# A change to a kernel

A Trainium2 kernel in Tile. Each change is traced through the code before it is run; then its result is given, and at the end why.

## The reference

~~~python
import jax, jax.numpy as jnp
from jax import lax
import numpy as np
D_MODEL = 1024
BATCH = 1
SEQ = 1024
DEPTH = 1
DEC_BATCH = 1
DEC_SEQ = 32
PAST_LEN = 512
CHUNK = 64
C_CONV = D_MODEL // 2
CONV_WIDTH = 31
N_HEADS = 8
HEAD_DIM = 64
D_ATTN = N_HEADS * HEAD_DIM
D_FF = 4 * D_MODEL
Q_BLOCK = 128
LN_EPS = 1e-5
ATTN_SCALE = HEAD_DIM ** -0.5
NEG_INF = -1e30
DN_ALPHA = (2 * DEPTH) ** 0.25
DN_BETA = (8 * DEPTH) ** -0.25
OFF_GLU = 0
OFF_Q = OFF_GLU + 2 * C_CONV
OFF_K = OFF_Q + D_ATTN
OFF_V = OFF_K + D_ATTN
OFF_F = OFF_V + D_ATTN
OFF_G = OFF_F + N_HEADS
D_IN = OFF_G + 2 * D_MODEL
kernel_name = "conformer_conv_fox_gated_hybrid_step"
def _layer_norm(x, g, b):
    xf = x.astype(jnp.float32)
    mu = jnp.mean(xf, axis=-1, keepdims=True)
    var = jnp.mean(jnp.square(xf - mu), axis=-1, keepdims=True)
    y = (xf - mu) * lax.rsqrt(var + LN_EPS) * g.astype(jnp.float32) + b.astype(jnp.float32)
    return y.astype(x.dtype)
def _in_proj(x, w_in, b_f):
    bsz, t, _ = x.shape
    p = jnp.einsum('btd,de->bte', x, w_in)
    u = p[..., OFF_GLU:OFF_GLU + C_CONV] * jax.nn.sigmoid(p[..., OFF_GLU + C_CONV:OFF_Q])
    q = p[..., OFF_Q:OFF_K].reshape(bsz, t, N_HEADS, HEAD_DIM)
    k = p[..., OFF_K:OFF_V].reshape(bsz, t, N_HEADS, HEAD_DIM)
    v = p[..., OFF_V:OFF_F].reshape(bsz, t, N_HEADS, HEAD_DIM)
    logf = jax.nn.log_sigmoid(p[..., OFF_F:OFF_G].astype(jnp.float32) + b_f.astype(jnp.float32))
    g_conv = jax.nn.sigmoid(p[..., OFF_G:OFF_G + D_MODEL])
    g_attn = jax.nn.sigmoid(p[..., OFF_G + D_MODEL:D_IN])
    return u, q, k, v, logf, g_conv, g_attn
def _conv_branch(u_ext, w_dw, b_dw, ln_g, ln_b, w_out):
    y = lax.conv_general_dilated(
        u_ext, w_dw[:, None, :].astype(u_ext.dtype), window_strides=(1,), padding='VALID',
        dimension_numbers=('NWC', 'WIO', 'NWC'), feature_group_count=C_CONV)
    y = jax.nn.silu(_layer_norm(y + b_dw, ln_g, ln_b))
    return jnp.einsum('btc,cd->btd', y, w_out)
def _fox_attend(q, k, v, cq, ck, q_pos, k_pos):
    s = jnp.einsum('bqhd,bkhd->bhqk', q, k).astype(jnp.float32) * ATTN_SCALE
    bias = jnp.swapaxes(cq, 1, 2)[:, :, :, None] - jnp.swapaxes(ck, 1, 2)[:, :, None, :]
    mask = k_pos[None, :] <= q_pos[:, None]
    s = jnp.where(mask, s + bias, NEG_INF)
    p = jax.nn.softmax(s, axis=-1)
    return jnp.einsum('bhqk,bkhd->bqhd', p.astype(v.dtype), v)
def _fox_prompt(q, k, v, logf):
    bsz, t = q.shape[:2]
    c = jnp.cumsum(logf, axis=1)
    k_pos = jnp.arange(t)
    def block(i):
        start = i * Q_BLOCK
        qb = lax.dynamic_slice_in_dim(q, start, Q_BLOCK, axis=1)
        cb = lax.dynamic_slice_in_dim(c, start, Q_BLOCK, axis=1)
        return _fox_attend(qb, k, v, cb, c, start + jnp.arange(Q_BLOCK), k_pos)
    o = lax.map(block, jnp.arange(t // Q_BLOCK))
    return jnp.moveaxis(o, 0, 1).reshape(bsz, t, D_ATTN)
def _fox_sample(q, k, v, logf, cache_k, cache_v, cache_logf):
    bsz, t = q.shape[:2]
    past = cache_k.shape[1]
    k_all = jnp.concatenate([cache_k, k], axis=1)
    v_all = jnp.concatenate([cache_v, v], axis=1)
    c = jnp.cumsum(jnp.concatenate([cache_logf.astype(jnp.float32), logf], axis=1), axis=1)
    o = _fox_attend(q, k_all, v_all, c[:, past:], c, past + jnp.arange(t), jnp.arange(past + t))
    return o.reshape(bsz, t, D_ATTN)
def _tail(x, y_conv, o_attn, g_conv, g_attn, w_attn_out, w_o, ln1_g, ln1_b, w_up, w_down, ln2_g, ln2_b):
    y_attn = jnp.einsum('bte,ed->btd', o_attn, w_attn_out)
    mix = jnp.einsum('btd,de->bte', g_conv * y_conv + g_attn * y_attn, w_o)
    x1 = _layer_norm(DN_ALPHA * x + mix, ln1_g, ln1_b)
    h = jnp.square(jax.nn.relu(jnp.einsum('btd,df->btf', x1, w_up)))
    return _layer_norm(DN_ALPHA * x1 + jnp.einsum('btf,fd->btd', h, w_down), ln2_g, ln2_b)
def setup_inputs(seed: int = 0) -> dict:
    key = jax.random.key(seed)
    ks = jax.random.split(key, 24)
    f32 = jnp.float32
    def nrm(k, shape, scale):
        return jax.random.normal(k, shape, f32) * scale
    return {
        "x_prompt": nrm(ks[0], (BATCH, SEQ, D_MODEL), 1.0),
        "x_sample": nrm(ks[1], (DEC_BATCH, DEC_SEQ, D_MODEL), 1.0),
        "cache_conv": nrm(ks[2], (DEPTH, DEC_BATCH, CONV_WIDTH - 1, C_CONV), 0.5),
        "cache_k": nrm(ks[3], (DEPTH, DEC_BATCH, PAST_LEN, N_HEADS, HEAD_DIM), 1.0),
        "cache_v": nrm(ks[4], (DEPTH, DEC_BATCH, PAST_LEN, N_HEADS, HEAD_DIM), 1.0),
        "cache_logf": jax.nn.log_sigmoid(3.0 + nrm(ks[5], (DEPTH, DEC_BATCH, PAST_LEN, N_HEADS), 1.0)),
        "w_in": nrm(ks[6], (DEPTH, D_MODEL, D_IN), D_MODEL ** -0.5),
        "b_f": 3.0 + nrm(ks[7], (DEPTH, N_HEADS), 0.5),
        "w_dw": nrm(ks[8], (DEPTH, CONV_WIDTH, C_CONV), CONV_WIDTH ** -0.5),
        "b_dw": nrm(ks[9], (DEPTH, C_CONV), 0.02),
        "ln_conv_g": 1.0 + nrm(ks[10], (DEPTH, C_CONV), 0.02),
        "ln_conv_b": nrm(ks[11], (DEPTH, C_CONV), 0.02),
        "w_conv_out": nrm(ks[12], (DEPTH, C_CONV, D_MODEL), C_CONV ** -0.5),
        "w_attn_out": nrm(ks[13], (DEPTH, D_ATTN, D_MODEL), D_ATTN ** -0.5),
        "w_o": nrm(ks[14], (DEPTH, D_MODEL, D_MODEL), DN_BETA * D_MODEL ** -0.5),
        "ln1_g": 1.0 + nrm(ks[15], (DEPTH, D_MODEL), 0.02),
        "ln1_b": nrm(ks[16], (DEPTH, D_MODEL), 0.02),
        "w_up": nrm(ks[17], (DEPTH, D_MODEL, D_FF), D_MODEL ** -0.5),
        "w_down": nrm(ks[18], (DEPTH, D_FF, D_MODEL), DN_BETA * D_FF ** -0.5),
        "ln2_g": 1.0 + nrm(ks[19], (DEPTH, D_MODEL), 0.02),
        "ln2_b": nrm(ks[20], (DEPTH, D_MODEL), 0.02),
    }
def reference(x_prompt, x_sample, cache_conv, cache_k, cache_v, cache_logf,
              w_in, b_f, w_dw, b_dw, ln_conv_g, ln_conv_b, w_conv_out, w_attn_out, w_o,
              ln1_g, ln1_b, w_up, w_down, ln2_g, ln2_b):
    xp, xs = x_prompt, x_sample
    conv_p, k_p, v_p, lf_p = [], [], [], []
    conv_s, k_s, v_s, lf_s = [], [], [], []
    hist = CONV_WIDTH - 1
    for l in range(DEPTH):
        u, q, k, v, logf, gc, ga = _in_proj(xp, w_in[l], b_f[l])
        u_ext = jnp.pad(u, ((0, 0), (hist, 0), (0, 0)))
        y_conv = _conv_branch(u_ext, w_dw[l], b_dw[l], ln_conv_g[l], ln_conv_b[l], w_conv_out[l])
        o_attn = _fox_prompt(q, k, v, logf)
        xp = _tail(xp, y_conv, o_attn, gc, ga, w_attn_out[l], w_o[l],
                   ln1_g[l], ln1_b[l], w_up[l], w_down[l], ln2_g[l], ln2_b[l])
        conv_p.append(u_ext[:, -hist:])
        k_p.append(k)
        v_p.append(v)
        lf_p.append(logf)
        u, q, k, v, logf, gc, ga = _in_proj(xs, w_in[l], b_f[l])
        u_ext = jnp.concatenate([cache_conv[l].astype(u.dtype), u], axis=1)
        y_conv = _conv_branch(u_ext, w_dw[l], b_dw[l], ln_conv_g[l], ln_conv_b[l], w_conv_out[l])
        o_attn = _fox_sample(q, k, v, logf, cache_k[l], cache_v[l], cache_logf[l])
        xs = _tail(xs, y_conv, o_attn, gc, ga, w_attn_out[l], w_o[l],
                   ln1_g[l], ln1_b[l], w_up[l], w_down[l], ln2_g[l], ln2_b[l])
        conv_s.append(u_ext[:, -hist:])
        k_s.append(k)
        v_s.append(v)
        lf_s.append(logf)
    return (xp, xs,
            jnp.stack(conv_p), jnp.stack(k_p), jnp.stack(v_p), jnp.stack(lf_p),
            jnp.stack(conv_s), jnp.stack(k_s), jnp.stack(v_s), jnp.stack(lf_s))
_drawn_inputs = setup_inputs
def setup_inputs(seed=0):
    import zlib
    import numpy as np
    out = dict(_drawn_inputs(seed))
    spreads = {}
    factors = {'cache_logf': 54.624,
     'b_dw': 8.0,
     'ln_conv_g': 23.718,
     'ln_conv_b': 24.564,
     'ln1_g': 2.745,
     'ln1_b': 2.741,
     'ln2_g': 8.194,
     'ln2_b': 8.374,
     'cache_k': 3.655}
    for name, (base, spread) in spreads.items():
        noise = np.random.default_rng([zlib.crc32(name.encode()), seed]).standard_normal(out[name].shape)
        drawn = base * np.exp(spread * noise) if base else spread * noise
        out[name] = __import__('jax').numpy.asarray(drawn.astype(out[name].dtype))
    for name, factor in factors.items():
        out[name] = (out[name] * factor).astype(out[name].dtype)
    return out
~~~

## The kernel

This version passes the check below. Parts that the changes do not touch are left out, as marked.

~~~python
from itertools import chain
from contextlib import ExitStack, contextmanager
import numpy as np
import concourse.bass as bass
from concourse import mybir
from concourse._compat import with_exitstack
F32 = mybir.dt.float32
F32R = mybir.dt.float32r
BF16 = mybir.dt.bfloat16
AF = mybir.ActivationFunctionType
ALU = mybir.AluOpType
AX = mybir.AxisListType
PSUM = bass.MemoryType.PSUM
P = 128
D = 1024
SEQ = 1024
DEC = 32
T = SEQ + DEC
NCH = 3
CH = T // NCH
# ... lines 21 to 26 left out
DH = 64
D_FF = 4096
EPS = 1e-5
ALPHA = 2.0 ** 0.25
BIG = 1e30
KD = D // P
# ... lines 33 to 37 left out
FB = 4
NFB = D_FF // P // FB
# ... lines 40 to 57 left out
RBIAS = 1000
KM = 3
PSUB = (0, 2)
SPOOL = (4, 5)
RSUB = (3, 4, 5, 6, 7)
RDVE = ((0, 1), (2,))
TAIL = (352, 352, 352)
CB = T // 4
NB = 4
GROUPS = ((0, 2), (1,), (3,))
ORDER = (0, 2, 1, 3)
NPL = 3
NLATE = 4
WO_AGAIN = (0, 6)
PAIRS = (*range(4, 15), 3, 15)
NKB = 6
NMARGIN = 2000.0
PRM = {}
NPRM = 0
for _name, _w in (("w_dw", NJ * WID), ("b_dw", NJ), ("lcg", NJ), ("lcb", NJ), ("l1g", KD),
                  ("l1b", KD), ("l2g", KD), ("l2b", KD), ("bf", H)):
    PRM[_name] = NPRM
    NPRM += _w
class Issue:
    def __init__(self, nc):
        self.nc = nc
        self.t = dict.fromkeys(("pe", "act", "dve", "pool", "dma"), 0.0)
        self.at, self.free, self.last = {}, {}, {}
# ... lines 86 to 88 left out
    def run(self, eng, cost, outs, ins):
# ... lines 90 to 99 left out
        for o in outs + ins:
            self.last[o.tensor.name] = max(e, self.last.get(o.tensor.name, 0.0))
    @staticmethod
    def key(ap):
        n = ap.tensor.name
        return (n, ap.offset) if n.startswith(("acc", "ys")) else n
# ... lines 106 to 116 left out
    def service(self):
        self.always()
        groups = set()
        for s in list(self.background):
            if s[2] in groups:
                continue
            while s[1] is not None and self.due(s[1]) <= self.t["pe"]:
                s[1] = next(s[0], None)
            if s[1] is None:
                self.background.remove(s)
            else:
                groups.add(s[2])
    def add(self, gen, group):
        s = [gen, ("pe", 0), group]
        self.background.append(s)
        return s
    def finish(self, last):
        for s in list(self.background):
            if last in self.background and s[2] == last[2]:
                while s[1] is not None:
# ... lines 137 to 142 left out
    def drain(self):
        while self.background:
            s = min(self.background, key=lambda s: max(self.due(s[1]), self.t["dve"] + SLACK))
            s[1] = next(s[0], None)
            if s[1] is None:
                self.background.remove(s)
    def pick(self, n, bias=0.0):
        pool, dve = (max(self.t[e], self.t["pe"] - 500) for e in ("pool", "dve"))
        return "pool" if pool + n * 1.97 + 150 + bias < dve + n * 1.01 + 80 else "dve"
    def step(self, force=False):
        while self.filler:
            f = self.filler[0]
            if f[1] is not None and not force and self.due(f[1]) > self.t["pe"]:
                return False
            more = next(f[0], False)
            if more is False:
                self.filler.pop(0)
# ... lines 160 to 164 left out
    def fill(self, *need):
        while self.due(need) > self.t["pe"] and self.quota >= 1 and self.step():
            self.quota -= 1
    @staticmethod
    def size(ap):
        n = 1
        for d in ap.shape[1:]:
# ... lines 172 to 176 left out
    def dma(self, out, in_, queue=None):
        self.run("dma", max(450, Issue.size(out) * out.shape[0] * 4 / 360), [out], [in_])
        out, in_ = (t.bitcast(F32) if t.dtype == F32R else t for t in (out, in_))
        (queue or self.nc.sync).dma_start(out, in_)
    def mm(self, ps, w, x, start, stop):
        n = self.size(ps)
        self.run("pe", 122 if n == CB else max(107, n / 2.36) if x.dtype != F32 else max(430, n * 1.71), [ps], [w, x])
# ... lines 184 to 187 left out
    def act(self, out, in_, func, bias=None, **kw):
        aps = [] if bias is None else [bias]
        self.run("act", self.size(in_) * 0.81 + (62 if self.psum(in_) else 103) + 93 * len(aps),
                 [out] + [v for k, v in kw.items() if k == "accum_out"], [in_] + aps)
        if bias is not None:
            kw["bias"] = bias
        self.nc.scalar.activation(out, in_, func, **kw)
# ... lines 195 to 197 left out
    def tt(self, out, a, b, op, eng="dve"):
        n = self.size(out)
        self.run(eng, n * 1.01 + 80 if eng == "dve" else n * 1.97 + 150, [out], [a, b])
        (self.nc.vector if eng == "dve" else self.nc.gpsimd).tensor_tensor(out, a, b, op)
# ... lines 202 to 204 left out
    def stt(self, out, a, s, b, op0, op1):
        self.run("dve", self.size(out) * 1.01 + 140, [out], [a, b])
        self.nc.vector.scalar_tensor_tensor(out, a, s, b, op0, op1)
# ... lines 208 to 210 left out
class Slots:
    def __init__(self, issue, pool):
        self.issue, self.pool, self.used = issue, pool, {}
    def tile(self, shape, dtype, name, tag=None, bufs=1):
        if tag is None:
            return self.pool.tile(shape, dtype, name=name)
        t = self.pool.tile(shape, dtype, name=name, tag=tag, bufs=bufs)
        used = self.used.setdefault(tag, [])
        used.append(t.tensor.name)
        if len(used) > bufs:
            self.issue.free[used[-1]] = self.issue.last.get(used[-1 - bufs], 0.0) + 60
        return t
def col(t, k):
    return t[:, k * P:(k + 1) * P]
def f32(t):
    return t.bitcast(F32)
@with_exitstack
def hybrid_layer(ctx: ExitStack, tc, io):
    nc = tc.nc
    I = Issue(nc)
    dma, mm, act, cp, tt, ts, stt = I.dma, I.mm, I.act, I.cp, I.tt, I.ts, I.stt
    ADD, SUB, MUL, MAX, MIN = ALU.add, ALU.subtract, ALU.mult, ALU.max, ALU.min
# ... lines 233 to 236 left out
    ctx.enter_context(tc.manual_schedule(engines={mybir.EngineType.PE, mybir.EngineType.DVE, mybir.EngineType.Activation, mybir.EngineType.Pool}))
    const = ctx.enter_context(pool("const"))
    ring = ctx.enter_context(pool("ring"))
    chunks = [slice(c * CH, (c + 1) * CH) for c in range(NCH)]
    qk_s = {n: tc.dram_tile([H * DH, T], F32, name=f"{n}_s") for n in ("qh", "ql", "kh", "kl")}
    v_s = tc.dram_tile([H, P, NT, P], F32, name="v_s")
    vn_s = tc.dram_tile([H, DEC, P], F32, name="vn_s")
    c_s = tc.dram_tile([4, P, P], F32, name="c_s")
    g_s = tc.dram_tile([16, P, T], F32, name="g_s")
# ... lines 246 to 252 stand in the diff
    eps = const.tile([P, 1], F32, name="eps")
    nc.gpsimd.memset(eps, EPS)
    tiny = const.tile([P, 1], F32, name="tiny")
    act(tiny, eps, AF.Sigmoid)
    def par(name, j):
        return prm[:, PRM[name] + j:PRM[name] + j + 1]
    plan = [io["w_in"][m] for j in range(NJ) for m in (NJ + j, j)]
    plan += [io["w_v"][half, g] for half in range(2) for g in range(2)]
    plan += [io["w_in"][m + j] for j in range(4) for m in (8, 12)]
    plan += [io["w_in"][16 + m] for m in range(16)]
    plan += [io["w_y"][m] for m in range(KD)]
    NWO = len(plan)
    plan += [io["w_o"][m] for m in range(KD)]
# ... lines 266 to 268 left out
    plan += [io["w_down"][fb, og] for og in range(4) for fb in range(NFB - NKB)]
    held = dict(raw=0, parts=0)
    kept = {NWO + m: lambda m=m: [row(7 + m + n, f"{x}_wo{m}") for n, x in enumerate(("whi", "wlo"))] for m in range(1, KD, 2)}
    class Weights:
# ... lines 273 to 275 left out
        def load(self):
            i = len(self.raw)
            held["raw"] += 1
            self.raw.append(ring.tile([P, RW // 2], F32, tag="raw", bufs=RAWB, name=f"raw{i}"))
            w = plan[i // 2]
            n = w.shape[1] // 2
            dma(self.raw[i][:, :n], w[:, i % 2 * n:(i % 2 + 1) * n])
        def split(self):
# ... lines 284 to 291 left out
            n = plan[i // 2].shape[1] // 2
            hi, lo = (t[:, i % 2 * n:(i % 2 + 1) * n] for t in self.parts[-1])
            raw = self.raw[i][:, :n]
            act(hi, raw, AF.Copy)
            tt(lo, raw, f32(hi), SUB, self.engine)
            held["raw"] -= 1
        def ahead(self):
            while len(self.raw) < 2 * self.limit and held["raw"] < RAWB:
                self.load()
            while self.halves < len(self.raw) and I.ready(self.raw[self.halves]) <= I.t["pe"] and \
# ... lines 302 to 305 left out
        def take(self):
            self.ahead()
            i = self.taken
            while self.halves < 2 * i + 2:
# ... lines 310 to 318 left out
    class Sums:
# ... lines 320 to 323 left out
                t = ring.tile([P, RW // 2], F32, tag="raw", bufs=RAWB, name=f"sraw{u}_{i}")[:, :512]
                dma(t, self.units[u][i])
                self.raw[u, i] = t
        def total(self, name, u, a, b, op):
            t = self.pool.tile([P, 512], F32, tag="sum", bufs=4, name=f"{name}_{u}")
            tt(t, a, b, op)
            self.sums[name, u] = t
        def step(self):
# ... lines 332 to 334 left out
            if u < len(self.units):
                raw = [self.raw.get((u, i)) for i in range(4)]
                if o == 2:
                    self.total("s1", u, raw[1], raw[3], ADD)
                    self.total("s2", u, self.sums["s1", u], raw[0], SUB)
                if o == 4:
                    self.total("s3", u, raw[0], raw[1], SUB)
                    self.load(u + 1, 0)
                    self.load(u + 1, 1)
                if o == 5:
                    self.total("s4", u, raw[2], self.sums["s2", u], SUB)
# ... lines 346 to 351 left out
                act(self.parts[n + 5][0], self.src[n + 5], AF.Copy)
            if n + 4 in self.parts:
                hi, lo = self.parts[n + 4]
                tt(lo, self.src[n + 4], f32(hi), SUB)
                if (n + 4) % 7 == 6:
                    self.load((n + 4) // 7 + 1, 3)
            return self.parts.pop(n, None)
    W = Weights()
    units = [[io["w_up"][2 * p + i][:, j * 512:j * 512 + 512] for j in range(2) for i in range(2)] for p in PAIRS]
    units += [[io["w_ds"][b, g, :, i, j, :] for j in range(2) for i in range(2)] for b in range(NKB) for g in range(2)]
    S = Sums(units)
    I.always = W.ahead
    def mm3(ps, terms, late=False, low=False):
# ... lines 365 to 370 left out
        for s, (_, i, j) in enumerate(order):
# ... lines 372 to 377 left out
        for _ in mm3(ps, terms, late):
            I.service()
    xp = ctx.enter_context(pool("x"))
    def row(i, name, dtype=F32R):
        return xp.tile([P, T], dtype, tag=f"x{i}", bufs=1, name=name)
    xh = [row(k, f"xh{k}") for k in range(KD)]
    xl = [row(KD + k, f"xl{k}") for k in range(KD)]
    def on_x(w, c, rows=None):
        return [(col(w[0], k), col(w[1], k), xh[k][:, chunks[c]], xl[k][:, chunks[c]]) for k in range(KD)]
    def gates(tiles, banks, staging, tag, bufs, xh_read=None):
        for m in tiles:
            w = W.take()
            split = xh_read is not None and m == tiles[-1]
            parts = {}
            for c in range(NCH):
# ... lines 393 to 404 left out
                for last in steps:
                    if not last:
                        yield None
                g = staging.tile([P, CH], F32, tag=tag, bufs=bufs, name=f"gt{m}_{c}")
                act(g, ps, AF.Copy)
# ... lines 410 to 413 left out
    with pool("conv") as pv_, pool("a") as pa, pool("pa", space=PSUM) as psa:
        num = [0]
        def bank(name):
            num[0] += 1
            return psa.tile([P, 512], F32, tag="acc", bufs=8, name=f"ps_{name}_{num[0]}")
# ... lines 419 to 452 left out
        for _ in range(WARM):
# ... lines 454 to 621 left out
        for half in range(2):
            ws = [W.take() for g in range(2)]
            for t in range(9):
# ... lines 625 to 640 left out
                hs = slice(4 * half, 4 * half + 4)
# ... lines 642 to 668 left out
        for _ in gates(range(GA), bank, pa, "sig", 4):
# ... lines 670 to 690 left out
    with pool("b") as pb, pool("pb", space=PSUM) as psb:
# ... lines 692 to 703 left out
            return psb.tile([P, 512], F32, tag="acc", bufs=2, name="ps_" + name)
        def load_head(h, i):
            hr = slice(h * DH, (h + 1) * DH)
# ... lines 707 to 721 left out
        def load_cached(g, i):
# ... lines 723 to 725 left out
            hs, hr = slice(2 * g, 2 * g + 2), slice(2 * g * DH, 2 * (g + 1) * DH)
# ... lines 727 to 815 left out
        def fold(pv, n, tag, outs, parts=1, into=None):
# ... lines 817 to 978 left out
    cblocks = [slice(b * CB, (b + 1) * CB) for b in range(NB)]
# ... lines 980 to 995 left out
    def run_sum(cs, m, s, tag, eng="dve"):
# ... lines 997 to 1006 left out
    def squares(sq, t, total, nth, n, tag):
# ... lines 1008 to 1011 left out
        if m == 2:
            total = tmp("lnvar", 2, f"lnvar_{tag}")[:, :n]
# ... lines 1014 to 1020 left out
    def norm_out(cs, tag, s, emit, need=()):
        turned.append(False)
        return norm_steps(cs, tag, s, emit, [s, *need], len(turned) - 1)
    def norm_steps(cs, tag, s, emit, need, nth):
# ... lines 1025 to 1032 left out
        total, sq = None, []
# ... lines 1034 to 1036 left out
        for m, t in enumerate(tiles):
            e = I.pick(n, SBIAS) if tag >= MUS else "dve"
            tt(t, t, mus if e == "pool" else mu, SUB, e)
            total = squares(sq, t, total, nth, n, tag)
# ... lines 1041 to 1046 left out
        act(rstd, var, AF.Sqrt, bias=eps)
        I.recip(rstd, rstd)
        for m in range(KD):
            emit(m, rstd, tiles)
            turned[nth] = m == KD - 1
            yield ("dve", "act", LAG)
    with pool("ps1", space=PSUM) as bank_pool[0]:
        yo = [cbank("yo", "mu", 2)[:, :CB]]
        with pool("y") as py:
# ... lines 1056 to 1060 left out
            order = [(m, b) for m in range(KD) for b in range(NB)]
# ... lines 1062 to 1065 left out
            def y_part(b, m, cs):
                w = yw[m]
                return [(col(w[0], 4 * b + k), col(w[1], 4 * b + k), h[:, cs], l[:, cs])
                        for k, (h, l) in enumerate(zip(yr["so"[b] + "h"], yr["so"[b] + "l"]))]
            def split(y, m, b):
                hi, lo = mt[b].both(m)
                act(hi, y, AF.Copy)
                tt(lo, y, f32(hi), SUB)
            mt = {b: Big(f"m{b}", b) for b in ORDER}
            for n, (m, b) in enumerate(order):
                if b == 0 and 0 < m < KD - 2:
                    load_gates(m + 2, py, 2)
                while first and len(ahead) < (5 if n < YM * NB else 1):
                    fm, fb = first.pop(0)
                    if fm == len(yw):
                        yw.append(W.take())
                    ps = cbank("yc")[:, :CB]
                    dense(ps, y_part(0, fm, cblocks[fb]))
                    ahead.append(ps)
                ps = yo.pop() if yo else cbank("yo", "mu", 2)[:, :CB]
                dense(ps, y_part(1, m, cblocks[b]))
                prod = [g[:, cblocks[b]] for g in g_rows[m]]
                for g in prod:
                    act(g, g, AF.Sigmoid)
                tt(prod[0], yc[m][:, cblocks[b]] if m < YM else ahead.pop(0), prod[0], MUL)
                tt(prod[1], ps, prod[1], MUL)
                tt(prod[0], prod[0], prod[1], ADD)
                if merged:
                    split(*merged.pop())
# ... lines 1095 to 1097 left out
            split(*merged.pop())
        ctx_g.close()
        acc = [row(m, f"acc{m}", F32) for m in range(KD)]
# ... lines 1101 to 1103 left out
        with pool("l1") as ln_pool[0]:
            LNW, LNQ = CB, 2
            for n, m in enumerate(m for m in range(0, KD, 2) if m not in WO_AGAIN):
                kept[NWO + m] = lambda n=n, m=m: [ln_pool[0].tile([P, T], F32R, tag=f"d{n}", bufs=2, name=f"{x}_wo{m}") for x in ("whi", "wlo")]
            xrs = []
            xorder = [(m, b) for g in GROUPS for m in range(KD) for b in g]
            def load_x(i):
                if i < len(xorder):
                    m, b = xorder[i]
                    xrs.append(tmp("xr", 3, f"xr2_{i}"))
                    dma(xrs[-1], io["x"][m, :, cblocks[b]])
            tl, th = {}, {}
            step_b = const.tile([P, 4], F32, name="step_b")
            tt(step_b, prm[:, PRM["l1b"] + 4:PRM["l1b"] + 8], prm[:, PRM["l1b"]:PRM["l1b"] + 4], SUB)
            def combine():
                for n, i in enumerate((2, 1, 3, 4)):
                    tl[i] = [row(8 + 2 * n + k, f"tl{i}_{k}") for k in range(2)]
                t1, t2 = slice(0, 2 * CB), slice(2 * CB, T)
                late = []
                def second():
                    while late:
                        i, k, t, hi = late.pop(0)
                        tt(tl[i][k // 2][:, k % 2 * 2 * CB:(k % 2 + 1) * 2 * CB], t, f32(hi), SUB)
                def put(i, k, t, m, cs):
                    if m not in th:
                        th[m] = row(m, f"th{m}")
                    act(th[m][:, cs], t, AF.Copy)
                    late.append((i, k, t, th[m][:, cs]))
                for k in range(4):
                    a, b, bias = acc[k], acc[4 + k], par("l1b", 4 + k)
                    d3, d2 = (ln_pool[0].tile([P, T], F32, tag="d0", bufs=2, name=f"d{i}_{k}") for i in (3, 2))
                    (d3, d1), (d2, d4) = ((d[:, t1], d[:, t2]) for d in (d3, d2))
                    stt(d3, b[:, t2], step_b[:, k:k + 1], a[:, t2], ADD, SUB)
                    tt(d1, a[:, t2], a[:, t1], SUB)
                    yield
                    second()
# ... lines 1140 to 1142 left out
                    stt(d2, b[:, t2], bias, d1, ADD, SUB)
                    stt(d4, b[:, t1], bias, d2, ADD, SUB)
                    yield
                    second()
# ... lines 1147 to 1149 left out
                second()
# ... lines 1151 to 1155 left out
            for group in GROUPS:
                sums = {}
                for m in range(KD):
                    again = m in wk
                    w = wk[m] if again else W.take()
                    for b in group:
                        load_x(taken + 2)
                        taken += 1
                        ps = cbank("o")[:, :CB]
                        dense(ps, [(col(w[0], k), col(w[1], k), *mt[b].both(k)) for k in range(KD)])
                        stt(acc[m][:, cblocks[b]], xrs.pop(0), ALPHA, ps, MUL, ADD)
                        sums[b] = run_sum(cblocks[b], m, sums.get(b), f"n1_{b}")
# ... lines 1168 to 1171 left out
                for b in group:
                    xc = Big(f"x1_{b}", b)
                    xt[b] = xc
                    def emit(m, rstd, tiles, xc=xc, b=b):
                        stt(tiles[m], tiles[m], par("l1g", m), rstd, MUL, MUL)
                        for m in range(max(m - 1, 0), m if m < KD - 1 else KD):
                            t = tiles[m]
                            hi, lo = xc.both(m)
                            act(hi, t, AF.Identity, bias=par("l1b", m))
                            dma(x1_s[m, :, cblocks[b]], t)
                            stt(lo, t, par("l1b", m), f32(hi), ADD, SUB)
                    x1_norm[b] = (I.add(norm_out(cblocks[b], f"n1_{b}", sums[b], emit), f"n1_{b}"))
            ws, pending = [], []
            def rest():
                if pending:
                    r, f, b = pending.pop(0)
                    act(r, r, AF.Square)
                    sp = ln_pool[0].tile([P, 2, CB], F32R, tag="spp", bufs=2, name=f"spp{f}_{b}")
                    act(sp[:, 0, :], r, AF.Copy)
                    halves.append((sp, r, f, b))
# ... lines 1192 to 1194 left out
            def second_half():
                sp, r, f, b = halves.pop(0)
                tt(sp[:, 1, :], r, f32(sp[:, 0, :]), SUB)
                dma(hp_s[f][:, :, cblocks[b]], sp)
            order = [(f, b) for b in ORDER for f in range(4)] + [(f, b) for f in range(4, 2 * NPL) for b in ORDER]
            sums = combine()
            for n, (f, b) in enumerate(order):
                if len(ws) == f:
                    ws.append(W.take())
                I.finish(x1_norm[b])
                if n >= len(order) - NB:
                    for i in ((0, 1, 2, 3), (), (), ())[n - len(order)]:
                        S.load(0, i)
                    for _ in range((0, 1, 2, 2)[n - len(order)]):
                        S.step()
                ps = cbank("up")[:, :CB]
                dense(ps, [(col(ws[f][0], k), col(ws[f][1], k), *xt[b].both(k)) for k in range(KD)])
# ... lines 1212 to 1218 stand in the diff
                    for _ in range(2):
                        next(sums, None)
                if len(pending) > 1:
                    rest()
                if b == ORDER[-1]:
                    W.drop()
            for _ in sums:
                pass
            while pending:
# ... lines 1228 to 1235 left out
    def product(name, terms):
        ps = pair_bank(name)
        for s, half in enumerate(terms):
            out = ps[:, s, :CB]
            for n, (wh, wl, h, l) in enumerate(half):
# ... lines 1241 to 1243 left out
        return ps[:, :, :CB]
    def x_op(i):
        def get(s, k):
            t1, t2 = cblocks[s], cblocks[2 + s]
# ... lines 1248 to 1250 left out
            return {1: th[k][:, t2], 2: th[4 + k][:, t2], 3: th[k][:, t1], 4: th[4 + k][:, t1]}[n], tl[n][k // 2][:, (k % 2 * 2 + s) * CB:(k % 2 * 2 + s + 1) * CB]
        return get
    loaded, hs = {}, {}
    places = [("quad", 2 + n, 0) for n in range(2)] + [("quad", n, half) for half in range(2) for n in range(2)]
    places += [("quad", 2 + n, 1) for n in range(2)] + [("row",)] + [("own", n) for n in range(3)]
    def unit(name, i):
        kind, *at = places[i]
        if kind == "quad":
            return [quad(at[0], x, at[1], f"{name}_").rearrange("p k t -> p (k t)") for x in "hl"]
        if kind == "row":
            return [row(14 + n, f"{name}_{n}") for n in range(2)]
        where = pw if at[0] < 2 else pd
        return [where.tile([P, T], F32R, tag=f"own{at[0]}{n}", bufs=1, name=f"{name}_{n}") for n in range(2)]
    def load_h():
        n = len(loaded)
        if n < 7 * NKB:
            u = unit(f"hu{n}", n % 12)
            for s in range(2):
                dma(u[s], h_s[n // 7][n % 7][:, s].rearrange("p f h x -> p (f h x)"))
            loaded[n] = u
    def load_hs(f, i):
        hs[f] = unit(f"hs{f}", i)
        for n in range(2):
# ... lines 1274 to 1295 stand in the diff
        def hidden(name):
            return ph.tile([P, 2, CB], F32, tag="r", bufs=8, name=name)
        def parts(r, dst, name, order):
            sp = []
            def first():
                sp.append(ph.tile([P, 2, 2, CB], F32R, tag="sp", bufs=4, name=name))
                act(sp[0].rearrange(order)[:, 0], r, AF.Copy)
            def second():
                hi, lo = (sp[0].rearrange(order)[:, i] for i in range(2))
                tt(lo, r, f32(hi), SUB)
                dma(dst, sp[0] if order.startswith("p s") else sp[0].rearrange("p h s x -> p h (s x)"))
            return first, second
        def operands(name, rs, dst):
            r11, r12, r21, r22 = rs
            t3 = []
            def less(a, b):
                return lambda: tt(a, a, b, SUB)
            def third():
                t3.append(ph.tile([P, 2, CB], F32, tag="t3", bufs=1, name=f"t3_{name}"))
                tt(t3[0], r22, r12, SUB)
            def of(i, r):
                return parts(r, dst(i), f"sp{i}_{name}", "p s h x -> p h s x")
# ... lines 1318 to 1324 left out
        def square(r):
            act(r, r, AF.Relu)
            act(r, r, AF.Square)
        steps = []
        def go(i):
            now = steps.pop(0) if steps else []
# ... lines 1331 to 1339 left out
        for p in PAIRS:
            late = [] if len(steps) < 8 else steps.pop()
            r21 = hidden(f"r21_{p}")
            act(r21, go(0), AF.Copy)
# ... lines 1344 to 1360 left out
            rs, kb, fp = [r11, r12, r21, r22], p // 2 - (NFB - NKB), p % 2
            if kb >= 0:
                steps = operands(f"{p}", rs, lambda i, kb=kb, fp=fp: h_s[kb][i][:, :, fp])
            else:
                (a0, a1), (b0, b1), (c0, c1), (d0, d1) = [
                    parts(rs[q], hp_s[2 * p + q // 2][:, :, q % 2 * 2 * CB:(q % 2 + 1) * 2 * CB], f"spp{q}_{p}", "p h s x -> p h s x")
                    for q in (0, 3, 1, 2)]
                steps = [[a0], [b0, a1], [c0, b1], [d0, c1], [d1]]
        acc = [row(m, f"acc2_{m}", F32) for m in range(KD)]
        aux = [t[:, h * 2 * CB:(h + 1) * 2 * CB] for t in [row(8 + n, f"aux{n}", F32) for n in range(6)] for h in range(2)]
        half1, half2 = slice(0, 2 * CB), slice(2 * CB, T)
        def total(q, i):
            if i in (0, 2, 3):
                return aux[3 * q + (0, None, 1, 2)[i]]
            return {1: acc[2 * q][:, half1], 5: acc[2 * q][:, half2], 6: acc[2 * q + 1][:, half1],
                    4: acc[2 * q + 1][:, half2]}[i]
        def x1_half(m, cs):
            t = pd.tile([P, 2 * CB], F32, tag="x1r", bufs=2, name=f"x1r{m}_{cs.start}")
# ... lines 1379 to 1392 stand in the diff
            a1, a6, a5 = (total(q, i) for i in (0, 2, 3))
            tt(c11, c11, a1, ADD)
            tt(a6, a6, a1, ADD)
            yield
            tt(a5, a5, a6, ADD)
            tt(a6, a6, c22, ADD)
            yield
            tt(c21, c21, a6, ADD)
# ... lines 1401 to 1409 stand in the diff
        extra, wd, pw = iter(()), [], None
# ... lines 1411 to 1422 stand in the diff
                    if steps:
                        for f in steps.pop(0):
                            f()
                    elif pw is None:
                        ctx_h.close()
                        pw = ctx.enter_context(pool("w"))
                        w1 = [pw.tile([P, RW], F32R, name=f"w{x}1") for x in "hl"]
                        pd = ctx_d.enter_context(pool("d"))
                    u = loaded[7 * kb + i]
                    for n in range(2):
                        q = 2 * g + n
                        ps = product(f"d{i}", [[(col(wh, 2 * n + f), col(wl, 2 * n + f), u[s][:, 2 * f * CB:(2 * f + 1) * CB],
                                                 u[s][:, (2 * f + 1) * CB:(2 * f + 2) * CB]) for f in range(2)] for s in range(2)])
                        v = total(q, i).rearrange("p (s x) -> p s x", s=2)
                        if kb == 0:
                            act(v, ps, AF.Copy)
                        else:
# ... lines 1440 to 1452 stand in the diff
                        W.limit = NPLAN + (1, 1.5, 1.5, 2, 3, 4, 4)[i]
                        W.ahead()
        for _ in range(4):
# ... lines 1456 to 1462 stand in the diff
    ctx_s.close()
    bank_pool[0] = ctx.enter_context(pool("ps3", space=PSUM))
    ln_pool[0] = ctx.enter_context(pool("l2"))
    LNW, LNQ = max(TAIL), 3
    W.limit = len(plan)
    def output(cs, new=False):
        n = cs.stop - cs.start
        if new:
            out = [row(8 + k, f"out{k}", F32)[:, :2 * n].rearrange("p (k t) -> p k t", k=2) for k in range(4)]
        def emit(m, rstd, tiles):
# ... lines 1473 to 1475 left out
            if e == "dve" and I.t["act"] > I.t["dve"]:
                stt(t, t, par("l2g", m), rstd, MUL, MUL)
                ts(o, t, par("l2b", m), None, ADD)
            else:
                tt(t, t, rstd, MUL, e)
                act(o, t, AF.Identity, bias=par("l2b", m), scale=par("l2g", m))
# ... lines 1482 to 1487 left out
    tail = [slice(a, b) for a, b in zip(ends, ends[1:])]
    def down_terms(m, cs):
        while len(wd) <= 2 * (m // 2) + 1:
            wd.append(W.take())
        return [(col(w[0], 2 * i + m % 2), col(w[1], 2 * i + m % 2), hs[4 * f + i][0][:, cs], hs[4 * f + i][1][:, cs])
                for f, w in enumerate(wd[2 * (m // 2):2 * (m // 2) + 2]) for i in range(FB)]
    def down_first(cs, tiles):
        ps = [cbank("dn")[:, :cs.stop - cs.start] for _ in range(tiles)]
        parts = [mm3(p, down_terms(m, cs)) for m, p in enumerate(ps)]
# ... lines 1497 to 1504 left out
    for i, cs in enumerate(tail):
# ... lines 1506 to 1515 left out
        for m in range(KD):
            ps = more(m)
            a = acc[m][:, cs]
            tt(a, ps, a, ADD)
            s = run_sum(cs, m, s, f"n2_{i}", I.pick(n, RBIAS))
        I.add(norm_out(cs, f"n2_{i}", s, output(cs), [acc[KD - 1][:, cs]]), f"n2_{i}")
    n, tag = cs.stop - cs.start, "n2_last"
    tiles = [a[:, cs] for a in acc]
# ... lines 1524 to 1526 left out
    def both(m):
        nonlocal var
        if m:
            tt(tiles[m], held_ps.pop(m), tiles[m], ADD)
        if 0 < m < KD - 1:
            tt(s, s, tiles[m], ADD, "pool" if m in SPOOL else "dve")
        var = squares(sq, tiles[m], var, nth, n, tag)
    for m in range(KD):
        held_ps[m] = more(m)
        if m == 0:
            tt(tiles[0], held_ps.pop(0), tiles[0], ADD)
            mu = cbank("mu_last", "mu", 2)[:, :n]
            part = spare("lnpart")
        if m == KM:
            mean(mu, [tiles[0]])
            act(part, mu, AF.Copy, scale=float(KD))
            for k in range(KD):
                tt(tiles[k], tiles[k], part, SUB, "dve" if k in PSUB else "pool")
# ... lines 1545 to 1553 left out
    both(KD - 1)
# ... lines 1555 to 1559 left out
    act(rest, md, AF.Copy)
    act(rest2, md, AF.Square)
    for m in RSUB:
        tt(tiles[m], tiles[m], rest, SUB, "pool")
    early, late = RDVE
    for m in early:
        tt(tiles[m], tiles[m], md, SUB)
    tt(rest2, ps, rest2, SUB)
    rstd = tmp("lnrstd", 2, "rstd_last")[:, :n]
    act(rstd, rest2, AF.Sqrt, bias=eps)
    for m in late:
        tt(tiles[m], tiles[m], md, SUB)
    I.recip(rstd, rstd)
    emit = output(cs, True)
    for m in range(KD):
        emit(m, rstd, tiles)
_OUTS = [("y", (KD, P, T)), ("conv_p", (P, NJ, HIST)), ("conv_d", (P, NJ, HIST)), ("k", (H * DH, T)),
         ("v", (T, H * DH)), ("logf", (P, 9, H))]
def _laid_out(inputs):
    a = {n: np.asarray(v) for n, v in inputs.items()}
    c = np.ascontiguousarray
    def tiles(w):
        k, n = w.shape
        return c(w.reshape(k // P, P, n // P, P).transpose(2, 1, 0, 3).reshape(n // P, P, k))
    def per(v):
        return v.reshape(-1, P).T
# ... lines 1586 to 1588 left out
    r["x"] = c(np.concatenate([a["x_prompt"][0], a["x_sample"][0]], 0).T.reshape(KD, P, T))
# ... lines 1590 to 1595 left out
    r["w_ds"] = c(a["w_down"][0].reshape(8, 2, 2, P, 2, 2, 2, P).transpose(0, 4, 3, 6, 2, 5, 1, 7)[NFB - NKB:].reshape(NKB, 2, P, 2, 2, 512))
    r["w_down"] = c(a["w_down"][0].reshape(8, FB, P, 4, 256).transpose(0, 3, 2, 1, 4).reshape(8, 4, P, 1024)[:NFB - NKB])
# ... lines 1598 to 1612 left out
def kernel(**inputs):
# ... lines 1614 to 1618 left out
    for name, a in _laid_out(inputs).items():
        arrays[f"in_{name}_dram"] = a
        io[name] = nc.dram_tensor(f"in_{name}_dram", a.shape, F32, kind="ExternalInput").ap()
    for name, shape in _OUTS:
        io[name] = nc.dram_tensor(f"out_{name}_dram", shape, F32, kind="ExternalOutput").ap()
# ... lines 1624 to 1639 left out
~~~

## The check

Each version is built for the chip and then run in the instruction-level simulator with its race detector on. The run must end, and the outputs must be finite and agree with the reference within bounds. A version can fail by a data race, a semaphore race, a deadlock, NaN or inf, wrong values, a read of memory that it has not written, or a refusal by the build. The simulator fills memory that was never written with NaN and refuses most reads of bytes that still belong to an earlier tile. Tile gives a tile its slot at its first write; tiles of one tag take their slots in the order in which the code first writes them, while other ready work may be reordered; a deadlock over slots is found when the kernel is built.

## Change 1, to the kernel above

~~~diff
--- before.py
+++ after.py
@@ -246,7 +246,8 @@
     s_s = [tc.dram_tile([NJ, P, T], F32, name=f"s{i}_s") for i in range(2)]
     x1_s = tc.dram_tile([KD, P, T], F32, name="x1_s")
     h_s = [[tc.dram_tile([P, 2, 2, 2, CB], F32, name=f"h{b}_{i}_s") for i in range(7)] for b in range(NKB)]
-    hp_s = [tc.dram_tile([P, T] if i < NLATE else [P, 2, T], F32, name=f"hp{i}_s") for i in range(4 * (NFB - NKB))]
+    hp_s = [tc.dram_tile([P, 2, T], F32, name=f"hp{i}_s") for i in range(4 * (NFB - NKB))]
+    hr_s = [tc.dram_tile([P, T], F32, name=f"hr{i}_s") for i in range(NLATE)]
     o_s = [tc.dram_tile([H * DH, T], F32, name=f"o{i}_s") for i in range(2)]
     ident = const.tile([P, P], F32, name="ident")
     prm = const.tile([P, NPRM], F32, name="prm")
@@ -1212,7 +1213,7 @@
                 r = tmp("rp", 5, f"r{f}_{b}")
                 act(r, ps, AF.Relu)
                 if f < NLATE:
-                    dma(hp_s[f][:, cblocks[b]], r)
+                    dma(hr_s[f][:, cblocks[b]], r)
                 else:
                     pending.append((r, f, b))
                 if n >= 12:
@@ -1274,22 +1275,24 @@
             dma(hs[f][n], hp_s[f][:, n, :])
     def late_hs():
         last = []
+        def second():
+            while last:
+                sp, raw, dst = last.pop()
+                tt(sp[:, 1, :], raw, f32(sp[:, 0, :]), SUB)
+                dma(dst, sp)
         for f in range(NLATE):
-            hs[f] = unit(f"hs{f}", 6 + f)
-            parts = [[t[:, n * 2 * CB:(n + 1) * 2 * CB] for t in hs[f]] for n in range(2)]
-            raw = [pd.tile([P, 2 * CB], F32, tag="x1r", bufs=2, name=f"hr{f}_{n}") for n in range(2)]
-            if last:
-                tt(*last.pop(), SUB)
-            for n in range(2):
-                dma(raw[n], hp_s[f][:, n * 2 * CB:(n + 1) * 2 * CB])
-            yield
-            for n in range(2):
-                act(raw[n], raw[n], AF.Square)
-                act(parts[n][0], raw[n], AF.Copy)
-            tt(parts[0][1], raw[0], f32(parts[0][0]), SUB)
-            last.append((parts[1][1], raw[1], f32(parts[1][0])))
-            yield
-        tt(*last.pop(), SUB)
+            for cs in (slice(0, 2 * CB), slice(2 * CB, T)):
+                raw = pd.tile([P, 2 * CB], F32, tag="x1r", bufs=2, name=f"hr{f}_{cs.start}")
+                dma(raw, hr_s[f][:, cs])
+                yield
+                yield
+                act(raw, raw, AF.Square)
+                sp = pd.tile([P, 2, 2 * CB], F32R, tag="hsp", bufs=2, name=f"hsp{f}_{cs.start}")
+                act(sp[:, 0, :], raw, AF.Copy)
+                second()
+                last.append((sp, raw, hp_s[f][:, :, cs]))
+                yield
+        second()
     with pool("ps2", space=PSUM) as psd:
         ctx_h, ctx_d = ExitStack(), ExitStack()
         ph = ctx_h.enter_context(pool("h"))
@@ -1379,14 +1382,18 @@
             dma(t, x1_s[m, :, cs])
             return t
         def residual():
-            for m in range(KD):
-                for cs in (half1,) if m % 2 else (half1, half2):
+            for q in range(4):
+                c11, c12, c21, a5 = total(q, 1), total(q, 5), total(q, 6), total(q, 3)
+                for m, cs, out, off in ((2 * q, half1, c11, None), (2 * q + 1, half1, c21, None), (2 * q + 1, half2, a5, c12),
+                                        (2 * q, half2, c12, None)):
                     t = x1_half(m, cs)
                     yield
                     yield
                     act(t, t, AF.Identity, bias=par("l1b", m))
                     yield
-                    stt(acc[m][:, cs], t, ALPHA, acc[m][:, cs], MUL, ADD)
+                    stt(out, t, ALPHA, out, MUL, ADD)
+                    if off is not None:
+                        stt(off, t, -ALPHA, off, MUL, ADD)
                     yield
         def combined(q):
             c11, c12, c21, c22 = total(q, 1), total(q, 5), total(q, 6), total(q, 4)
@@ -1401,9 +1408,6 @@
             tt(c22, c22, a5, ADD)
             yield
             tt(c12, c12, a5, ADD)
-            x = x1s.pop(q)
-            act(x, x, AF.Identity, bias=par("l1b", 2 * q + 1))
-            stt(c22, x, ALPHA, c22, MUL, ADD)
         kept[NPLAN + 1] = lambda: w1
         for n in range(3):
             kept[NPLAN + 3 + 2 * n] = lambda n=n: unit(f"wk{n}", 3 + n)
@@ -1411,12 +1415,11 @@
         pair_bank("skip")
         for kb in range(NKB):
             if kb == 1:
-                extra = residual()
+                extra = chain(residual(), late_hs())
             for g in range(2):
                 end = kb == NKB - 1 and g == 1
                 if end:
                     extra = chain(combined(0), combined(1))
-                    x1s = {q: x1_half(2 * q + 1, half2) for q in range(2)}
                 for i in range(7):
                     wh, wl = S.step()
                     next(extra, None)
@@ -1440,13 +1443,8 @@
                             tt(v, ps, v, ADD)
                     if g == 1 or kb == 0 and i == 0:
                         load_h()
-                    if (kb, g, i) == (NKB - 2, 1, 3):
-                        extra = chain(extra, late_hs())
-                    if (kb, g, i) == (NKB - 1, 0, 6):
-                        for _ in extra:
-                            pass
-                        for f in range(NLATE, 5):
-                            load_hs(f, 6 + f)
+                    if kb == NKB - 1 and g == 0 and 0 < i < 6:
+                        load_hs(i - 1, 5 + i)
                     if end:
                         if 0 < i < 4:
                             load_hs(4 + i, i - 1)
@@ -1456,7 +1454,6 @@
             wd.append(W.take())
         for _ in extra:
             pass
-        x1s.update({q: x1_half(2 * q + 1, half2) for q in (2, 3)})
         for _ in chain(combined(2), combined(3)):
             pass
         ctx_d.close()
~~~

### Trace

1. The hunks in order.
   - Hunk 1: `hp_s` becomes eight tiles, all `[P, 2, T]`. New `hr_s` holds NLATE = 4 tiles `[P, T]`.
   - Hunk 2: the relu rows with `f < NLATE` go to `hr_s[f]` instead of `hp_s[f]`.
   - Hunk 3: `late_hs` no longer fills `hs[f]` in SBUF. It loads `hr_s`, squares, splits into a new tag `hsp` (bufs 2) and stores to `hp_s[f]`, using tag `x1r` for staging.
   - Hunk 4: `residual` runs over q with four entries each, and can subtract from `off`.
   - Hunk 5: `combined` loses its `x1s` lines.
   - Hunk 6: `extra = chain(residual(), late_hs())` at kb 1; `x1s` goes.
   - Hunk 7: the late chaining, the drain at (5, 0, 6) and the load of `range(NLATE, 5)` go. `load_hs(i - 1, 5 + i)` comes in for i = 1 to 5.
   - Hunk 8: the second `x1s` update goes.

2. Shapes in hunks 1 and 2. CB = 1056/4 = 264. `dma(hr_s[f][:, cblocks[b]], r)` moves [128, 264] into a `[P, T]` tile for all four b, so hr_s[0..3] are fully written. `hp_s` has 4·(8−6) = 8 tiles. Row f ≥ 4 goes through `second_half`, `dma(hp_s[f][:, :, cblocks[b]], sp)`, with `sp` of `[P, 2, CB]`. These shapes agree.

3. Who writes hp_s[0..3] now? Three writers exist in the printed code.
   - `second_half` takes only rows placed in `pending`, which is f = 4, 5 (order runs to 2·NPL = 6).
   - `parts(... hp_s[2 * p + q // 2] ...)` runs only when kb = p//2 − 2 is negative. PAIRS is 4..14, 3, 15, so only p = 3 qualifies, giving indices 6 and 7.
   - The new `late_hs`, through `second()`: `dma(dst, sp)` with `dst = hp_s[f][:, :, cs]`.
   So `late_hs` alone supplies hp_s[0..3].

4. Who reads them? `load_hs(i - 1, 5 + i)` at kb = 5, g = 0, i = 1..5 gives f = 0 at place 6, f = 1 at 7, f = 2 at 8, f = 3 at 9 and f = 4 at 10. Its body is `dma(hs[f][n], hp_s[f][:, n, :])` for both n. The places match the former `6 + f`. Whether `late_hs` has written by then depends on how often `extra` is advanced.

5. Count the advances. Within the kb loop the only printed advance is `next(extra, None)`, once per i, and that loop body is shown complete between the listing and the diff. `extra` is set at kb = 1. From there kb 1..4 give 4·14 = 56 calls, and kb 5, g 0 gives 7, so 63 in all. At kb 5, g 1, `end` holds and `extra = chain(combined(0), combined(1))` drops the old chain.

6. Count the stops in `residual`. Each entry has `x1_half`, yield, yield, `act`, yield, `stt`, yield: four stops. There are 4 q × 4 entries = 16 entries, 64 stops.
   - First trip: call 1 loads t for entry 0, call 2 passes, call 3 does the `act`, call 4 the `stt`.
   - Middle: entry 7 takes calls 29 to 32, in kb 3.
   - Last: entry 15 takes calls 61 to 64. Call 63, at (5, 0, 6), performs its `act` and stops before its `stt`.
   `chain` enters `late_hs` only on call 65. It needs 4·2·3 = 24 stops of its own besides.

7. Is the remainder drained elsewhere? The old text had `for _ in extra: pass` at (5, 0, 6), and that block is removed. The surviving `for _ in extra` after the kb loop sees only the `combined` chain. The old version had 12 entries, 48 stops, and then forced the rest through. Nothing closes the gap here: `late_hs` never runs its first statement, so no instruction writing hp_s[0..3] is ever issued.

8. Consequence at the first read. Iteration (5, 0, 1) is call 58, during entry 14 of `residual`. There `load_hs(0, 6)` issues DMA reads of hp_s[0], which no earlier or later code writes. f = 1, 2, 3 follow in the next three iterations. f = 4 reads hp_s[4], written in the earlier phase, and is sound. This is code structure, so no schedule changes it. The DRAM holds only fill there, and `down_terms` later feeds hs[0..3] to the matmuls.

9. A second loss from the same count: entry 15 is (2q, half2, c12, None) with q = 3. Its `stt` is lost, so acc[6] lacks ALPHA·x1 on its second half. That would be finite but wrong, and is met later than step 8.

10. Is the `residual` algebra otherwise sound? Adding t to a5 sends it into c22 and c12 through `tt(c22, c22, a5, ADD)` and `tt(c12, c12, a5, ADD)`. `off` = c12 takes −ALPHA·t, which cancels it in c12 alone. The targets are written at kb 0 by `act(v, ps, AF.Copy)` before kb 1, and later products only add. This closes.

11. Remaining operand checks. The new `stt` has SBUF tensors with an immediate −ALPHA, the same form as its neighbour. `hsp` would take 2·2·264·2·4 = 8448 bytes per partition, but its tile is never requested. `residual` keeps `x1r` at bufs 2 with one tile live at a time, and the removed `x1s` tiles leave the tag without other holders. No wait was written by hand in the removed blocks; Tile's dependency tracking orders a reader after a writer, and for hp_s[0..3] there is no writer to order against.

12. Weighing. The certain fault met first is the read of hp_s[0..3], never written. The missing residual term comes behind it. The unwritten fill could instead surface as NaN, or the builder could object to a tile without a write, but the nearest description is a read of unwritten memory. The forecast is a failure by that read.

Verdict before the run: it reads memory that it has not written, or goes out of bounds (chance of passing: 3 in 100).

### Result

The version produced NaN or inf.

~~~text
NonfiniteError: hp0_s_118 has 135168 nan elements, 100%
~~~

## Trying a fix

Steps 5 to 8 found this fault: the sole writer of `hp_s[0]` to `hp_s[3]` is `late_hs`, queued behind 64 stops and given 63 calls. The message's `hp0_s_118` is `hp_s[0]`; its 135168 NaN elements are half of `[P, 2, T]`, 128·1056, one `load_hs` slice.

~~~diff
--- before.py
+++ after.py
@@ -1423,5 +1423,6 @@
                 for i in range(7):
                     wh, wl = S.step()
-                    next(extra, None)
+                    for _ in range(2):
+                        next(extra, None)
                     if steps:
                         for f in steps.pop(0):
~~~

Two calls per iteration give 112 before kb 5. The chain needs 64 + 24 + 1 = 89 and ends at (4, 0, 2), before `load_hs(0, 6)`, so step 9's lost `stt` also returns. The main new risk is space: `hsp` is now allocated, two slots of 4224 bytes per partition, beside pools whose full size is not printed. `combined` still starts after group 0's last product, so its faster pace is sound. Chance of passing: 77 in 100.

The patched version was refused by the build.

~~~text
ValueError: Not enough space for pool "d" with 20.625 kb per partition, max_allocated=0 in MemoryType.SB. There was 15.25 kb per partition left
  Pool allocated at kernel.py:235
  line 1623, in kernel: hybrid_layer(tc, io)
  line 235, in pool: with tc.tile_pool(name=name, bufs=1, reuse_waits="tile", **kw) as p:
~~~

### A second try, on top of the first

The first patch met its fault, but its forecast risk came true: `late_hs` now runs, so its tag `hsp` is allocated. The build gives pool "d" 20.625 kb against 15.25 left, 21120 bytes against 15616. The 21120 are `own2` at 2·4224 = 8448, `x1r` at 2·2112 = 4224, and `hsp`, two slots of 2·528·4 = 4224, another 8448. Change 1 added `hsp`, but never reached it. Without it 12672 are used, leaving 2944: not even one old slot. With the other tags of pool "d" as they are, an `hsp` slot there can take at most 2944 bytes. Pieces of CB columns make it 2·264·4 = 2112, and only one fits. `second()` is moved to run before the next `hsp` tile is first written; in the old order that write would wait for a store that the code writes after it.

~~~diff
--- before.py
+++ after.py
@@ -1282,13 +1282,13 @@
                 dma(dst, sp)
         for f in range(NLATE):
-            for cs in (slice(0, 2 * CB), slice(2 * CB, T)):
-                raw = pd.tile([P, 2 * CB], F32, tag="x1r", bufs=2, name=f"hr{f}_{cs.start}")
+            for cs in cblocks:
+                raw = pd.tile([P, 2 * CB], F32, tag="x1r", bufs=2, name=f"hr{f}_{cs.start}")[:, :CB]
                 dma(raw, hr_s[f][:, cs])
                 yield
                 yield
+                second()
                 act(raw, raw, AF.Square)
-                sp = pd.tile([P, 2, 2 * CB], F32R, tag="hsp", bufs=2, name=f"hsp{f}_{cs.start}")
+                sp = pd.tile([P, 2, CB], F32R, tag="hsp", bufs=1, name=f"hsp{f}_{cs.start}")
                 act(sp[:, 0, :], raw, AF.Copy)
-                second()
                 last.append((sp, raw, hp_s[f][:, :, cs]))
                 yield
~~~

Pool "d" now asks 12672 + 2112 = 14784 bytes of 15616. Sixteen pieces need 64 + 48 + 1 = 113 calls; 112 fall before kb 5, the last in (5, 0, 0), ahead of every `load_hs` of these rows. At most two `x1r` tiles are live, and one `hsp` slot is released before its next write. What remains is a hidden third fault, such as a left-out use of the places or the rebuilt residual. Chance of passing: 85 in 100.

The patched version passed the check.

The run confirms both patches together: `late_hs` finishes before its rows are read, and pool "d" fits. The second patch was not tested without the first, and the patched version was not run on a chip. The patch cures the fault. It gives up the second `hsp` slot, so each piece's copy waits for the previous store, and half the trips between staging steps. `combined` is advanced twice per trip too. Draining `extra` before the first `load_hs(i - 1, 5 + i)` was another place; it was not run, and it would have needed the space for `hsp` as well.

## Why change 1 failed

The rule comes from the code and the check: a generator issues only what its advances reach, and in the simulator a DRAM tile that nothing stores to holds NaN. Before the change, `late_hs` filled `hs[f]` directly and `for _ in extra:` forced it through.

The second fault's rule comes from the build: a pool's tags, each slot size times `bufs`, must fit the space left. A tag whose generator never starts is not counted.

A chip would be harmed too (not run): no store is ever issued, so the products would take whatever those DRAM bytes held.

The trace in hindsight. The cause was reached; steps 5 to 8 decided it. Step 12 named the right read but forecast the wrong report: it and the verdict chose a read of unwritten memory over NaN, and the run reported NaN. Step 9's lost `stt` of entry 15 is real by the code, though the message does not show it; in the patched version it is issued on call 64 of 112 before kb 5. Step 11 sized `hsp` rightly and passed over it as never requested; once requested, it did not fit. Steps 3 and 8 assume that no left-out line writes `hp_s[0]` to `hp_s[3]`; for `hp_s[0]` the message's 100% bears that out.

To carry over. When work is moved into a generator advanced once per loop trip and a forced drain is removed, count its yields against the advances left before the first read of what it stores, and before the variable holding it is replaced. Then size the tiles that it will allocate once it does run.
